# A change to a kernel

A Trainium2 kernel in raw Bass. Each change is traced through the code before it is run; then its result is given, and at the end why.

## The inputs

From the reference program:

~~~python
D_MODEL = 1024
BATCH = 1
SEQ = 512
DEPTH = 1
GLA_HEADS = 4
GLA_DK_HEAD = 64
GLA_DV_HEAD = 128
GLA_DK = GLA_HEADS * GLA_DK_HEAD
GLA_DV = GLA_HEADS * GLA_DV_HEAD
GLA_GATE_RANK = 16
GLA_GATE_TAU = 16.0
GLA_CHUNK = 64
SWA_Q_HEADS = 8
SWA_KV_HEADS = 2
SWA_HEAD_DIM = 64
SWA_WINDOW = 128
SWA_BLOCK = 128
SWA_Q_DIM = SWA_Q_HEADS * SWA_HEAD_DIM
SWA_KV_DIM = SWA_KV_HEADS * SWA_HEAD_DIM
POOL_GROUPS = 4
POOL_GROUP_DIM = 128
POOL_DIM = POOL_GROUPS * POOL_GROUP_DIM
POOL_WINDOWS = (2, 4, 8, 16)
N_BRANCHES = 3
D_FF = 2816
CONV_WIDTH = 3
RMS_EPS = 1e-6
SPLIT_SIZES = (GLA_DK, GLA_DK, GLA_DV, GLA_GATE_RANK, GLA_DV,
               SWA_Q_DIM, SWA_KV_DIM, SWA_KV_DIM,
               POOL_DIM,
               N_BRANCHES * D_MODEL)
N_IN = sum(SPLIT_SIZES)
SPLIT_POINTS = tuple(int(v) for v in np.cumsum(SPLIT_SIZES)[:-1])
DEPTH_2 = 2
CHUNK = 64
QBLOCK = 128
N_A = DEPTH_2 // 2
N_B = DEPTH_2 - N_A
FOX_HEADS = 16
FOX_HEAD_DIM = 64
MLA_HEADS = 16
CONV_W = 3
def setup_inputs(seed=0):
    out = dict(first_inputs(seed))
    for name, value in second_inputs(seed + 1).items():
        if name != "x":
            out[name + "_2"] = value
    return out
def setup_inputs(seed=0):
    import zlib
    import numpy as np
    out = dict(_drawn_inputs(seed))
    spreads = {}
    factors = {'gla_b_gate': 2.723,
     'swa_sinks': 6.131,
     'ffn_conv_b': 6.574,
     'fox_norm_2': 8.0,
     'kv_in_norm_2': 8.0,
     'kv_norm_2': 8.0,
     'mla_norm_2': 8.0,
     'q_norm_2': 8.0,
     'ffn_norm_2': 7.84,
     'ffn_conv_b_2': 8.0,
     'final_norm_2': 2.839}
    for name, (base, spread) in spreads.items():
        noise = np.random.default_rng([zlib.crc32(name.encode()), seed]).standard_normal(out[name].shape)
        drawn = base * np.exp(spread * noise) if base else spread * noise
        out[name] = __import__('jax').numpy.asarray(drawn.astype(out[name].dtype))
    for name, factor in factors.items():
        out[name] = (out[name] * factor).astype(out[name].dtype)
    return out
~~~

## The kernel

This version passes the check below. Parts that the changes do not touch are left out, as marked.

~~~python
from contextlib import ExitStack
import numpy as np
import concourse.bass as bass
from concourse import mybir
ALU = mybir.AluOpType
ACT = mybir.ActivationFunctionType
AX = mybir.AxisListType
F32 = mybir.dt.float32
F32R = mybir.dt.float32r
BF16 = mybir.dt.bfloat16
U8 = mybir.dt.uint8
P = 128
# ... lines 13 to 15 left out
KD = D // P
# ... lines 17 to 60 left out
def linear_plan():
    chunks = []
    def add(*parts):
# ... lines 64 to 69 left out
    def whole(group, blocks=KD):
        for first in range(0, blocks, BLOCKS):
            add((group, group, first, min(BLOCKS, blocks - first)))
    def tokens(groups, matrix, first, blocks):
        chunks.append([(group, matrix, first, blocks, 0) for group in groups])
    def ffn(f):
        if f == 0:
            for first in range(0, KD, 2):
                add(*((group, group, first, 2) for group in UP0_HEAD))
        for q in range(0 if f else 2, KF):
            whole(f"gate{f}.{q}")
            whole(f"val{f}.{q}")
        for j in range(KD):
            whole(f"down{f}.{j}", KF)
    for first in range(0, KD, 2):
        add(*((group, group, first, 2) for group in IN_HEAD))
# ... lines 86 to 93 left out
    for j in range(KD):
        whole(f"wout.{j}")
    ffn(0)
# ... lines 97 to 110 left out
    ffn(1)
# ... lines 112 to 115 left out
    add(("kn.0", "kn.0", 0, LORA_K), ("kn.1", "kn.1", 0, LORA_K))
# ... lines 117 to 129 left out
    for first in range(0, MLA_H, BLOCKS):
        for j in range(2):
            add((f"mlao.{j}", f"mlao.{j}", first, BLOCKS))
    for j in range(2, KD):
        whole(f"mlao.{j}", MLA_H)
    ffn(2)
    return chunks
CHUNK_PARTS, PARTS, DONE, FREED = [], {}, {}, []
_n = 0
for _chunk in linear_plan():
    for _group, _, _first, _blocks, _col in _chunk:
        _n += 1
        PARTS.setdefault(_group, []).append((len(CHUNK_PARTS), _first, _blocks, _col))
        DONE[_group] = _n
# ... lines 144 to 146 left out
DRAIN = {_group: _e + 1 for _e, _group in enumerate(sorted(DONE, key=DONE.get))}
def bank_table():
    bank, prior, last, turn = {}, {}, {}, 0
# ... lines 150 to 156 left out
        bank[group], prior[group] = b, last.get(b, 0)
        last[b] = DRAIN[group]
    return bank, prior
BANK, PRIOR = bank_table()
# ... lines 161 to 163 left out
for _name, _n in [("mixpre", 8), ("mixpost", 8), ("ffnpre0", 8), ("ffnpost", 8), ("fox", 8), ("ffnpre1", 8),
# ... lines 165 to 171 left out
for _name, _n in [("ident", P), ("ones", P), ("sel", FOX_H), ("whole", 1), ("rest", 1), ("eps", 1), ("one", 1), ("inv", 4 * PAD)]:
# ... lines 173 to 175 left out
def on_chip_model(nc, xT, weights, params, consts, masks16, masks8, gate_up, pool_w, rope, resets, outT):
    with ExitStack() as ctx:
# ... lines 178 to 198 left out
        X = keep("X", [P, KD, T])
# ... lines 200 to 204 left out
        RSTD = keep("RSTD", [P, T])
        sumsq_at = keep.at
        SUMSQ = keep("SUMSQ", [P, T])
        sq_at = keep.at
        SQ = keep("SQ", [P, 2, T])
# ... lines 210 to 272 left out
        FB = nc.alloc_sbuf_tensor_at("FB", [P, KD, T], F32, offset=hh_at)
        ffn = Region(arena)
        ACTH = ffn("ACTH", [P, KF, T], F32R)
        ACTL = ffn("ACTL", [P, KF, T], F32R)
        U = ffn("U", [P, 2, 2 + T])
        CV = ffn("CV", [P, 2, T])
# ... lines 279 to 336 left out
        assert max(r.at for r in (mix, tmp, ffn, fox, mla)) <= arena + ARENA
        ps = ctx.enter_context(nc.psum_tensor("ps", [P, 8, T], F32))
# ... lines 339 to 341 left out
        lin_done, drained = sem("lin_done"), sem("drained")
        h_hi, h_lo, sq_done, sumsq, cleared = sem("h_hi"), sem("h_lo"), sem("sq_done"), sem("sumsq"), sem("cleared")
        stat_done, ln_done, rstd_done, x_done = sem("stat_done"), sem("ln_done"), sem("rstd_done"), sem("x_done")
# ... lines 345 to 355 left out
        post_dve = sem("post_dve")
# ... lines 357 to 365 left out
        SQ_AT, HH_AT, STAT_AT = {}, {}, {}
        n_sq = n_hh = 0
        for k, (site, squares, tiles) in enumerate(
                [("mixpre", 8, 8), ("mixpost", 8, 0), ("ffnpre0", 8, 8), ("ffnpost", 8, 0), ("fox", 8, 8),
                 ("ffnpre1", 8, 8), ("kvin", 8, 8), ("kvn", 2, 0), ("mla", 0, 8), ("qn", 6, 0), ("ffnpre2", 8, 8),
                 ("final", 8, 0)]):
            SQ_AT[site], HH_AT[site] = n_sq, n_hh
            n_sq, n_hh = n_sq + squares, n_hh + tiles
        for k, site in enumerate(["mixpre", "mixpost", "ffnpre0", "ffnpost", "fox", "ffnpre1", "kvin", "kvn", "qn",
# ... lines 375 to 377 left out
        def par(name, at=0, n=1):
            return PAR[:, bass.ds(PARAM[name] + at, n)]
        def con(name, n=1, at=0):
            return CON[:, CONST[name] + at:CONST[name] + at + n]
        ident, ones = con("ident", P), con("ones", P)
        def tile(t, j):
            return t[:, bass.ds(j, 1), :].rearrange("p a n -> p (a n)")
# ... lines 385 to 395 left out
        def _(sp):
# ... lines 397 to 401 left out
            for n in range(KD // 2):
                sp.dma_start(X[:, 2 * n:2 * n + 2, :], xT[:, 2 * n:2 * n + 2, :]).then_inc(x_in[n], 16)
# ... lines 404 to 411 left out
            for c in range(RING, CHUNKS):
                sp.wait_ge(lin_done, FREED[c - RING])
# ... lines 414 to 417 left out
            for j in range(KD):
                sp.wait_ge(out_ready, j + 1)
                sp.dma_start(outT[:, j, :], X[:, j, :]).then_inc(out_done, 16)
# ... lines 421 to 429 left out
        def _(pe):
# ... lines 431 to 439 left out
            def part(name, at, hi, lo, ready=None, tiles=None):
                c, first, blocks, col = PARTS[name][at]
                begin, end = tiles or (first, first + blocks)
                if begin == 0:
                    bank_free(name)
                chunk_ready(c)
                slot, last = c % RING, at == len(PARTS[name]) - 1
                for k in range(begin, end):
                    n = k - first
                    w = slice(col + n * P, col + (n + 1) * P)
                    if ready:
                        pe.wait_ge(ready[0], ready[1] + k + 1)
                    mm = split_mm(ps[:, BANK[name], :], WHI[:, slot, w], WLO[:, slot, w], hi[k], lo[k],
                                  k == 0, last and n == blocks - 1)
                if end == first + blocks:
                    mm.then_inc(lin_done, 1)
            def group(name, hi, lo, ready=None):
                for at in range(len(PARTS[name])):
                    part(name, at, hi, lo, ready)
            def token_part(name, at, width, hi, lo, last, rows, ready=None):
                if at == 0:
                    bank_free(name)
                c, first, blocks, col = PARTS[name][at]
                chunk_ready(c)
                slot, per = c % RING, width // P
                for n, r in enumerate(rows):
                    o, q = ps[:, BANK[name], n * width:(n + 1) * width], slice(r * P, (r + 1) * P)
                    for m in range(blocks // per):
                        k, w = first // per + m, slice(col + m * width, col + (m + 1) * width)
                        if ready:
                            pe.wait_ge(ready[0], ready[1] + k + 1)
                        pe.matmul(o, hi[k][:, q], WHI[:, slot, w], start=k == 0, stop=False)
                        pe.matmul(o, lo[k][:, q], WHI[:, slot, w], start=False, stop=False)
                        mm = pe.matmul(o, hi[k][:, q], WLO[:, slot, w], start=False, stop=k == last - 1)
                mm.then_inc(lin_done, 1)
# ... lines 475 to 480 stand in the diff
                return h_lo, HH_AT[site]
            M_, CQ_, L_ = (as_tiles(MH), as_tiles(ML)), (as_tiles(CQH), as_tiles(CQL)), (as_tiles(LH), as_tiles(LL))
            FO_, MO_ = (as_tiles(FOH), as_tiles(FOL)), (as_tiles(MOH), as_tiles(MOL))
            branches = [(as_tiles(a), as_tiles(b)) for a, b in ((YGH, YGL), (YSH, YSL), (YPH, YPL))]
            def by_token_scale(site):
                pe.wait_ge(rstd_done, STAT_AT[site] + 1)
                for n in range(NT):
                    mm = pe.matmul(ps[:, 7, n:n + 1], RSTD[0:1, n * P:(n + 1) * P], CON[0:1, CONST["ones"]:CONST["ones"] + 1],
                                   start=True, stop=True)
                mm.then_inc(col_done, 1)
            def gla_scores(level):
                if level:
                    pe.wait_ge(g_lev, level)
                for pair in range(2):
                    if level:
                        pe.wait_ge(g_sel, 4 * (level - 1) + 2 * pair + 2)
                    for n in range(pair * 2, pair * 2 + 2):
                        for a in range(2):
                            for v in range(2):
                                rows = slice(v * 64, v * 64 + 64)
                                if level:
                                    at = slice(a * T + n * P, a * T + (n + 1) * P)
                                    k_, q_ = KT[rows, at], QT[rows, at]
                                else:
                                    k_, q_ = FT[rows, F_K + a, n * P:(n + 1) * P], FT[rows, F_Q + a, n * P:(n + 1) * P]
                                col = (n % 2 * 2 + a) * P
                                mm = pe.matmul(ps[:, 2 + 2 * v + pair, col:col + P], k_, q_, start=True, stop=True)
                    mm.then_inc(g_s, 1)
            def gla_turn_keys():
                pe.wait_ge(g_kd, 1)
                for n in range(NT):
                    pe.wait_ge(g_sel, NT * len(LEVELS) + n + 1)
                for n in range(NT):
# ... lines 514 to 540 left out
            def gla_sum(h):
# ... lines 542 to 544 left out
                pe.matmul(ps[:, 6, :], ones, SQ[:, h % 2, :], start=True, stop=True).then_inc(g_ss, 1)
# ... lines 546 to 598 left out
            stats("mixpre", 8)
# ... lines 600 to 648 left out
            branch(POOL, 2)
            swa_scores(0)
            gate(POOL, 4)
            gate(POOL, 5)
            swa_turn(0)
            branch(POOL, 3)
            swa_weigh(0)
            swa_scores(1)
            branch(POOL, 4)
            gate(POOL, 6)
            branch(POOL, 5)
            swa_turn(1)
            branch(POOL, 6)
            swa_weigh(1)
            swa_scores(2)
            gate(POOL, 7)
            gate(SWA, 0)
            swa_turn(2)
            branch(POOL, 7)
            swa_weigh(2)
            swa_scores(3)
            gate(SWA, 1)
            gate(SWA, 2)
            swa_turn(3)
            gate(SWA, 3)
            swa_weigh(3)
            gate(SWA, 4)
            for j in range(KD):
                if j >= 3:
                    gate(*((SWA, j + 2) if j < 6 else (GLA, j - 6)))
                branch(SWA, j)
            for j in range(KD):
                if j < 6:
                    gate(GLA, j + 2)
# ... lines 683 to 689 stand in the diff
                if f == 0:
                    for at in range(4):
                        for name in UP0_HEAD:
                            part(name, at, *h, by_tile(site))
                    stats(site, 8)
                for q in range(0 if f else 2, KF):
                    group(f"gate{f}.{q}", *h, by_tile(site) if q == 0 else None)
                    if q == 0:
                        stats(site, 8)
                    group(f"val{f}.{q}", *h)
# ... lines 700 to 706 stand in the diff
                        bank, col, length = ROWS[i]
                        own = ps[:, B + bank, col + i * P:col + (i + 1) * P]
                        for m, (q_, k_) in enumerate(pairs):
                            pe.matmul(ps[:, B + bank, col:col + length], q_[:, i * P:(i + 1) * P], k_[:, 0:length],
                                      start=m == 0, stop=False)
                        mm = pe.matmul(own, M16[:, 0:P], M16[:, full * P:(full + 1) * P], start=False, stop=True)
                    mm.then_inc(a_s, 1)
            def turn(n, B, probs):
                pe.wait_ge(a_p, n + 1)
                for bank, tiles in ((0, (0,)), (1, (1, 3)), (2, (2,))):
                    for j in tiles:
                        _, col, _ = COLS[j]
                        for i in range(j, NT):
                            rb, rc, _ = ROWS[i]
                            at = rb * T + rc + j * P
                            mm = pe.transpose(ps[:, B + bank, col + (i - j) * P:col + (i - j + 1) * P],
                                              probs[:, at:at + P], ident)
                    mm.then_inc(a_t, 1)
            def weigh(n, out, turned, values):
                pe.wait_ge(a_pt, n * 3 + 3)
                for j in range(NT):
                    bank, col, length = COLS[j]
                    mm = pe.matmul(out[:, j * P:T], values(j), turned[:, bank * T + col:bank * T + col + length],
                                   start=j == 0, stop=j == NT - 1)
                mm.then_inc(a_o, 1)
            for half in range(2):
                for at in range(NT):
                    for r in range(NT):
                        token_part(f"fv{half}.{r}", at, 512, *H, KD, (r,), None if half else by_tile("fox"))
                if half == 0:
                    stats("fox", 8)
                    group("foxf", *H)
                    by_token_scale("fox")
            def fox_scores(p, h):
# ... lines 741 to 790 left out
            ffn(1)
            group("ckv0", *H, by_tile("kvin"))
            stats("kvin", 8)
# ... lines 794 to 796 left out
            stats("kvn", 2)
# ... lines 798 to 800 left out
            for n in range(NT):
                mm = pe.matmul(ps[:, 7, n:n + 1], RSTDK[0:1, n * P:(n + 1) * P],
                               CON[0:1, CONST["ones"]:CONST["ones"] + 1], start=True, stop=True)
# ... lines 804 to 866 left out
            stats("qn", 6)
            group("qr.0", *CQ_, (lat_done, LORA_K))
            group("qn.0", *CQ_)
            group("qn.1", *CQ_)
            for p in range(MLA_H // 2 - 1):
                mla_pair(p)
            last_pair(MLA_H // 2 - 1)
            for j in range(2, KD):
                group(f"mlao.{j}", *MO_)
            ffn(2)
            stats("final", 8)
        @block.scalar
        def _(act):
            cast = [0]
            def casts(last):
                for c in range(cast[0], min(last + 1, CHUNKS)):
                    slot, cols = c % RING, chunk_cols(c)
                    act.wait_ge(w_in[slot], 16 * (c // RING + 1))
                    act.activation(WHI[:, slot, 0:cols], RAW[:, slot, 0:cols], ACT.Copy).then_inc(w_hi, 1)
                cast[0] = max(cast[0], last + 1)
            def apart():
                act.sem_inc(waited, 1)
            def product(name):
                act.wait_ge(drained, DRAIN[name])
            def root(site, n, target):
                at = STAT_AT[site]
                act.wait_ge(stat_done, at + 1)
                act.activation(target[:, :], ps[:, 7, :], ACT.Ln, bias=con("eps"), scale=1.0 / n).then_inc(ln_done, 1)
                act.wait_ge(ln_done, at + 1)
                act.activation(target[:, :], target[:, :], ACT.Exp, scale=-0.5).then_inc(rstd_done, 1)
            def square(j, slot, source, site):
                act.wait_ge(sumsq, j + (SQ_AT[site] + 1))
                apart()
                act.activation(SQ[:, slot, :], source, ACT.Square).then_inc(sq_done, 1)
            def h_tile(j, slot, gain, site, squares=True):
                apart()
# ... lines 903 to 908 stand in the diff
                        body(i * 2 + k, k)
            act.wait_ge(cleared, 1)
            act.activation(RSTD[:, 0:1], SUMSQ[:, 0:1], ACT.Square).then_inc(warm, 1)
            act.wait_ge(warm, 1)
            act.wait_ge(par_in, 16)
            for n in range(KD // 2):
                act.wait_ge(x_in[n], 16)
                for j in (2 * n, 2 * n + 1):
                    h_tile(j, j % 2, "mixpre", "mixpre", False)
                casts(n)
                for j in (2 * n, 2 * n + 1):
                    square(j, j % 2, tile(X, j), "mixpre")
            casts(chunk_of("v.0", 0))
            root("mixpre", D, RSTD)
            def gla_level(level):
                act.wait_ge(g_ex, level)
                act.activation(EX[:, :], EX[:, :], ACT.Exp).then_inc(g_dec, 1)
            casts(chunk_of("v.0", 2))
            act.wait_ge(g_z, 2)
            act.activation(GL[:, :], GZ[:, :], ACT.Abs).then_inc(g_act, 1)
            act.wait_ge(g_act, 1)
            act.activation(GL[:, :], GL[:, :], ACT.Exp, scale=-1.0).then_inc(g_act, 1)
            act.wait_ge(g_act, 2)
            act.activation(GL[:, :], GL[:, :], ACT.Ln, bias=con("one")).then_inc(g_act, 1)
            casts(chunk_of("pu0"))
            gla_level(1)
            casts(chunk_of("pu3"))
            gla_level(2)
            casts(chunk_of("sv"))
            gla_level(3)
            casts(chunk_of("sq0"))
            gla_level(4)
            casts(chunk_of("sq1"))
            gla_level(5)
# ... lines 943 to 952 left out
            def pool_hi(g):
                act.wait_ge(p_o, g + 1)
                act.activation(YPH[:, g, :], ps[:, 7, :], ACT.Copy, scale=par("pscale", g)).then_inc(p_hi, 1)
# ... lines 956 to 959 left out
            product("r3")
            act.activation(TR[:, :, :], FT[:, F_R:F_R + 4, :], ACT.Tanh, scale=0.5).then_inc(g_silu, 1)
            casts(chunk_of("r3") + RING)
            def head_square(h):
# ... lines 964 to 966 left out
                act.activation(SQ[:, h % 2, :], ps[:, 2 + h, :], ACT.Square).then_inc(g_sq, 1)
            def gate(b, j):
                n = GATE_AT[b, j]
                product(f"g{b}.{j}")
# ... lines 971 to 1007 left out
                act.activation(YSH[:, :, n * P:(n + 1) * P],
                               ps[:, 6, :].rearrange("p (g q) -> p g q", g=4), ACT.Copy).then_inc(s_hi, 1)
            swa_exp(0)
            gate(POOL, 4)
            gate(POOL, 5)
            swa_turned(0)
            casts(chunk_of("y2.3") + RING)
            swa_hi(0)
            swa_exp(1)
            casts(chunk_of("y2.4") + RING)
            gate(POOL, 6)
            casts(chunk_of("y2.5") + RING)
            swa_turned(1)
            casts(chunk_of("y2.6") + RING)
            swa_hi(1)
            swa_exp(2)
            gate(POOL, 7)
            gate(SWA, 0)
            swa_turned(2)
            casts(chunk_of("y2.7") + RING)
            swa_hi(2)
            swa_exp(3)
            gate(SWA, 1)
            gate(SWA, 2)
            swa_turned(3)
            gate(SWA, 3)
            swa_hi(3)
            gate(SWA, 4)
            casts(chunk_of("y1.2") + RING - 1)
            for j in range(3, KD):
                gate(*((SWA, j + 2) if j < 6 else (GLA, j - 6)))
                casts(chunk_of(f"y1.{j}") + RING - 1)
            for j in range(6):
                gate(GLA, j + 2)
# ... lines 1042 to 1049 stand in the diff
            casts(chunk_of("gate0.2"))
            root("ffnpre0", D, RSTD)
            def ffn(f, down_body):
                func = ACT.Gelu_apprx_tanh if f == 0 else ACT.Silu
                for q in range(KF):
                    act.wait_ge(acts, q + (KF * f + 1))
                    for m, name in enumerate((f"gate{f}.{q}", f"val{f}.{q}")):
                        at = q * 8 + 4 * m
                        casts(chunk_of(name) + 3)
                        product(name)
                        apart()
                        act.activation(CV[:, m, :], U[:, m, 2:2 + T], ACT.Identity, bias=par(f"conv{f}", at + 3),
                                       scale=par(f"conv{f}", at + 2)).then_inc(tap, 1)
                    act.wait_ge(conv_done, q + (KF * f + 1))
# ... lines 1064 to 1072 stand in the diff
            casts(chunk_of("foxf"))
            root("fox", D, RSTD)
            def softmax_exp(n, r, B, probs):
                for b, tiles in enumerate(BY_BANK):
                    act.wait_ge(a_m, n * 3 + (b + 1))
                    for i in tiles:
                        bank, col, length = ROWS[i]
                        last = act.activation(probs[:, bank * T + col:bank * T + col + length],
                                              ps[:, B + bank, col:col + length], ACT.Exp, bias=NM[:, r, i:i + 1],
                                              accum_out=SUM[:, r, i:i + 1])
                    last.then_inc(a_e, 1)
            def copy_turned(n, B, turned):
                for b, length in enumerate((T, T, 2 * P)):
                    act.wait_ge(a_t, n * 3 + (b + 1))
                    act.activation(turned[:, b * T:b * T + length], ps[:, B + b, 0:length], ACT.Copy).then_inc(a_pt, 1)
            casts(chunk_of("foxf") + 3)
            act.wait_ge(f_dve, 1)
            act.activation(FZ[:, 1, :], FZ[:, 0, :], ACT.Abs).then_inc(f_act, 1)
            act.wait_ge(f_act, 1)
            act.activation(FZ[:, 1, :], FZ[:, 1, :], ACT.Exp, scale=-1.0).then_inc(f_act, 1)
            act.wait_ge(f_act, 2)
            act.activation(FZ[:, 1, :], FZ[:, 1, :], ACT.Ln, bias=con("one")).then_inc(f_act, 1)
            casts(chunk_of("fv1.3") + 3)
            def stage_values(p, r):
                apart()
                act.activation(VST[:, r, :, :], FV[:, :, bass.ds(p * P, P)], ACT.Copy).then_inc(f_v, 1)
            def query_parts(p):
                product(f"fq.{p}")
                for h in range(2):
                    half = slice(64 * h, 64 * h + 64)
                    last = act.activation(QA[half, p % 2, h, :, :], QFULL[half, :].unsqueeze(1).broadcast_to([64, 2, T]),
                                          ACT.Copy)
                last.then_inc(fq_hi, 1)
            def key_parts(p):
                product(f"fk.{p}")
# ... lines 1108 to 1127 left out
            product("fv1.3")
# ... lines 1129 to 1133 left out
            for j in range(KD):
                casts(chunk_of(f"foxo.{j}") + 3)
                product(f"foxo.{j}")
                h_tile(j, j % 2, "ffnpre1", "ffnpre1")
            root("ffnpre1", D, RSTD)
            ffn(1, lambda j: h_tile(j, j % 2, "kvin", "kvin"))
            for j in range(6):
                h_tile(j, 0, "mla", "mla", False)
            root("kvin", D, RSTD)
# ... lines 1143 to 1145 left out
            for j in range(LORA_K):
                product(f"ckv{j}")
                act.activation(LH[:, j, :], CKV[:, j, :], ACT.Copy, scale=par("kvn", j)).then_inc(lat_hi, 1)
                square(j, (SQ_AT["kvn"] + j) % 2, CKV[:, j, :], "kvn")
            casts(chunk_of("dq.0") + 3)
            root("kvn", LORA_K * P, RSTDK)
            for j in range(QLORA_K):
                casts(chunk_of(f"dq.{j}") + 3)
                product(f"dq.{j}")
                act.activation(CQH[:, j, :], CQ[:, j, :], ACT.Copy, scale=par("qn", j)).then_inc(lat_hi, 1)
                square(j, (SQ_AT["qn"] + j) % 2, CQ[:, j, :], "qn")
            root("qn", QLORA_K * P, RSTD)
            def query_hi(n):
                product(f"qn.{n}")
                act.activation(QNH[:, n % 2, :], QNF[:, n % 2, :], ACT.Copy).then_inc(q_hi, 1)
            def key_hi(n):
                product(f"kn.{n}")
# ... lines 1163 to 1216 left out
            for j in range(KD):
                casts(chunk_of(f"mlao.{j}") + 3)
                product(f"mlao.{j}")
                h_tile(j, j % 2, "ffnpre2", "ffnpre2")
            root("ffnpre2", D, RSTD)
            ffn(2, lambda j: square(j, j % 2, tile(X, j), "final"))
            root("final", D, RSTD)
        @block.vector
        def _(dve):
            dve.sem_inc(sumsq, 2)
            dve.sem_inc(acts, 1)
            dve.sem_inc(f_y, 1)
            dve.sem_inc(m_y, 2)
            clears = [0]
            def mul(out, a, b):
                return dve.tensor_tensor(out, a, b, ALU.mult)
            def stt(out, a, scalar, b, op0, op1):
                return dve.scalar_tensor_tensor(out, a, scalar, b, op0, op1)
            def clear_sum(site):
                if STAT_AT[site]:
                    dve.wait_ge(stat_done, STAT_AT[site])
                dve.memset(SUMSQ[:, :], 0.0).then_inc(cleared, 1)
                dve.wait_ge(cleared, STAT_AT[site] + 1)
            def add_square(j, slot, site):
                dve.wait_ge(sq_done, j + (SQ_AT[site] + 1))
                dve.wait_ge(sumsq, j + (SQ_AT[site] + 2))
                dve.tensor_tensor(SUMSQ[:, :], SUMSQ[:, :], SQ[:, slot, :], ALU.add).then_inc(sumsq, 1)
            def lo_tile(j, gain, site):
                dve.wait_ge(h_hi, j + (HH_AT[site] + 1))
                hi, lo = H_OF.get(site, H)
                stt(lo[j], tile(X, j), par(gain, j), hi[j].bitcast(F32), ALU.mult, ALU.subtract).then_inc(h_lo, 1)
# ... lines 1248 to 1255 left out
            for n in range(KD // 2):
                dve.wait_ge(x_in[n], 16)
                for j in (2 * n, 2 * n + 1):
                    lo_tile(j, "mixpre", "mixpre")
                for j in (2 * n, 2 * n + 1):
                    add_square(j, j % 2, "mixpre")
# ... lines 1262 to 1265 left out
            def drain(name, out, factor=None):
                dve.wait_ge(lin_done, DONE[name])
                if factor is None:
                    mul(out, ps[:, BANK[name], :], RSTD[:, :]).then_inc(drained, 1)
                else:
                    stt(out, ps[:, BANK[name], :], factor, RSTD[:, :], ALU.mult, ALU.mult).then_inc(drained, 1)
            def drain_rows(name, out, r, rcol):
                dve.wait_ge(lin_done, DONE[name])
                dve.tensor_scalar(out, ps[:, BANK[name], :], rcol[:, r:r + 1], None, ALU.mult).then_inc(drained, 1)
# ... lines 1275 to 1278 left out
            def drain_by_token(name, out, rows, width, rcol):
                n = rows[1] - rows[0]
                dve.wait_ge(lin_done, DONE[name])
                mul(out, ps[:, BANK[name], :].rearrange("p (n w) -> p n w", n=n),
# ... lines 1283 to 1314 left out
            for a in range(2):
                dve.tensor_scalar(GZ[:, a * T:(a + 1) * T], ps[:, 2 + a, :], par("bgate", a), None, ALU.add
                                  ).then_inc(g_z, 1)
            dve.wait_ge(g_act, 3)
            stt(GZ[:, :], GZ[:, :], 0.0, GL[:, :], ALU.min, ALU.subtract).then_inc(g_dve, 1)
            dve.memset(ATT[:, :, :, :], 0.0)
            dve.wait_ge(g_dve, 1)
            dve.tensor_scalar(GL[:, :], GZ[:, :], 1.0 / 16, None, ALU.mult).then_inc(g_dve, 1)
            dve.wait_ge(g_dve, 2)
            dve.tensor_tensor_scan(BC[:, :], RESET[:, :], GL[:, :], 0.0, ALU.mult, ALU.add).then_inc(g_dve, 1)
# ... lines 1325 to 1365 left out
            for c in range(NCHUNK - 1):
                for a in range(2):
                    add = ps[:, 2 + 2 * a + c % 2, c // 2 * P:(c // 2 + 1) * P]
                    if c == 0:
                        ins = dve.tensor_copy(SALL[:, a, 1, :], add)
                    else:
                        dve.wait_ge(g_st, 2 * c - 1 + a)
                        ins = stt(SALL[:, a, c + 1, :], SALL[:, a, c, :], EBL[:, a, c:c + 1], add, ALU.mult, ALU.add)
# ... lines 1374 to 1376 left out
            def pool_diff(g):
# ... lines 1378 to 1382 left out
                while k < w:
                    steps(dve.tensor_tensor(b[:, PAD:], a[:, PAD:], a[:, PAD - k:PAD + T - k], ALU.add))
# ... lines 1385 to 1387 left out
                steps(stt(DIFF[:, g % 2, :], a[:, PAD:], 1.0 / w, u, ALU.mult, ALU.subtract))
                steps(mul(b[:, PAD:2 * PAD], a[:, PAD:2 * PAD], con("inv", PAD, g * PAD)))
                dve.tensor_tensor(DIFF[:, g % 2, 0:PAD], b[:, PAD:2 * PAD], u[:, 0:PAD], ALU.subtract).then_inc(p_d, 1)
            def pool_lo(g):
                dve.wait_ge(p_hi, g + 1)
                stt(YPL[:, g, :], ps[:, 7, :], par("pscale", g), YPH[:, g, :].bitcast(F32),
                    ALU.mult, ALU.subtract).then_inc(p_y, 1)
# ... lines 1395 to 1408 left out
            for h in range(GLA_H):
                last = stt(FT[:, F_R + h, :], TR[:, h, :], 1.0, FT[:, F_R + h, :], ALU.add, ALU.mult)
# ... lines 1411 to 1416 left out
            def weighted(b, j, target):
                n, y = GATE_AT[b, j], f"y{b}.{j}"
                dve.wait_ge(gated, n + 1)
                dve.wait_ge(lin_done, DONE[y])
                stt(target[:, :], ZG[n % GATES_KEPT][:, :], 1.0, ps[:, BANK[y], :], ALU.add, ALU.mult).then_inc(drained, 1)
                dve.wait_ge(drained, DRAIN[y])
            def branch(b, j):
                if b == POOL:
                    weighted(b, j, ACC[j])
                else:
                    weighted(b, j, BR)
                    merging(dve.tensor_tensor(ACC[j][:, :], ACC[j][:, :], BR[:, :], ALU.add))
                if b == GLA:
                    dve.tensor_scalar(tile(MH, j), ACC[j][:, :], 0.5, None, ALU.mult).then_inc(merged, 1)
                    dve.wait_ge(merged, j + 1)
                    stt(tile(ML, j), ACC[j][:, :], 0.5, tile(MH, j).bitcast(F32), ALU.mult, ALU.subtract
                        ).then_inc(merged_tiles, 1)
            def head_out(h):
# ... lines 1435 to 1439 left out
                norm(stt(GT[:, :], GT[:, :], par("gla", h), FT[:, F_R + h, :], ALU.mult, ALU.mult))
                norm(dve.tensor_scalar(YGH[:, h, :], GT[:, :], 0.5, None, ALU.mult))
                norm(stt(YGL[:, h, :], GT[:, :], 0.5, YGH[:, h, :].bitcast(F32), ALU.mult, ALU.subtract))
# ... lines 1443 to 1454 left out
            def swa_max(n):
                dve.wait_ge(s_s, n + 1)
                swa(dve.tensor_reduce(MX[:, :], ps[:, 2:6, :].rearrange("p b (v k) -> p (b v) k", v=2), AX.X, ALU.max))
                swa(dve.tensor_tensor(MX[:, :], MX[:, :], par("sink", 0, 8), ALU.max))
                dve.tensor_scalar(NMX[:, :], MX[:, :], -1.0, None, ALU.mult).then_inc(s_m, 1)
                dve.tensor_tensor(DS[:, :], par("sink", 0, 8), MX[:, :], ALU.subtract).then_inc(s_m, 1)
            def swa_normalise(n):
                dve.wait_ge(s_e, n + 1)
                swa(dve.tensor_tensor(DEN[:, :], SSUM[:, :], ES[:, :], ALU.add))
# ... lines 1464 to 1492 left out
            gate(SWA, 2)
            gate(SWA, 3)
            swa_lo(3)
            gate(SWA, 4)
            for j in range(KD):
                if j >= 3:
                    gate(*((SWA, j + 2) if j < 6 else (GLA, j - 6)))
                branch(SWA, j)
            for j in range(KD):
                if j < 6:
                    gate(GLA, j + 2)
                branch(GLA, j)
            def ffn(f):
                dve.memset(U[:, :, 0:2], 0.0)
                scale_known(f"ffnpre{f}")
                steps = Steps(dve, ffn_dve, KF * 5 * f)
                for q in range(KF):
                    for m, name in enumerate((f"gate{f}.{q}", f"val{f}.{q}")):
                        drain(name, U[:, m, 2:2 + T])
                    for m in range(2):
                        dve.wait_ge(tap, q * 2 + (2 * KF * f + m + 1))
                        at = q * 8 + 4 * m
                        steps(stt(CV[:, m, :], U[:, m, 1:1 + T], par(f"conv{f}", at + 1), CV[:, m, :],
                                  ALU.mult, ALU.add))
                        last = stt(CV[:, m, :], U[:, m, 0:T], par(f"conv{f}", at), CV[:, m, :], ALU.mult, ALU.add)
                        if m == 0:
                            last.then_inc(conv_done, 1)
                        else:
                            steps(last)
                    dve.wait_ge(act_done, q + (KF * f + 1))
                    steps(mul(CV[:, 1, :], CV[:, 0, :], CV[:, 1, :]))
                    hi, lo = ACTS[f]
                    steps(dve.tensor_scalar(hi[q], CV[:, 1, :], 1.0, None, ALU.mult))
# ... lines 1526 to 1543 stand in the diff
                    name = f"{stage}.{j}"
                    dve.wait_ge(lin_done, DONE[name])
                    dve.tensor_tensor(tile(X, j), tile(X, j), ps[:, BANK[name], :], ALU.add).then_inc(drained, 1)
                    if gain:
                        lo_tile(j, gain, site)
                    add_square(j, j % 2, site)
            def into_fb(stage, site):
                clear_sum(site)
# ... lines 1552 to 1559 stand in the diff
            into_fb("down0", "ffnpost")
            post_norm("ffnpost", "fox", KD)
            def row_maxima(n, r, B):
                for b, tiles in enumerate(BY_BANK):
                    dve.wait_ge(a_s, n * 3 + (b + 1))
                    for i in tiles:
                        bank, col, length = ROWS[i]
                        last = dve.tensor_reduce(NM[:, r, i:i + 1], ps[:, B + bank, col:col + length], AX.X, ALU.max,
                                                 negate=True)
                    last.then_inc(a_m, 1)
            def normalise(n, r, probs):
                dve.wait_ge(a_e, n * 3 + 3)
                dve.reciprocal(RS[:, r, :], SUM[:, r, :]).then_inc(a_rs, 1)
                dve.wait_ge(a_rs, n + 1)
                for i in range(NT):
                    bank, col, length = ROWS[i]
                    at = probs[:, bank * T + col:bank * T + col + length]
                    last = dve.tensor_scalar(at, at, RS[:, r, i:i + 1], None, ALU.mult)
                last.then_inc(a_p, 1)
            scale_known("fox")
            col_scale(2)
            for r in range(NT):
                drain_rows(f"fv0.{r}", FV[:, r, 0:512], r, RCOL)
            drain("foxf", FZ[:, 0, :])
            dve.wait_ge(drained, DRAIN["foxf"])
            dve.tensor_scalar(FZ[:, 0, :], FZ[:, 0, :], par("bfox"), None, ALU.add).then_inc(f_dve, 1)
            dve.memset(ONES[:, :], 1.0).then_inc(f_cum, 1)
            dve.wait_ge(f_cum, 1)
            for target, first, h in ((QA, 96, 0), (KA, 64, 0), (QA, 32, 1), (KA, 0, 1)):
                rows = slice(first, first + 32)
                dve.tensor_copy(target[rows, :, h, 0, :], ONES[rows, :].unsqueeze(1).broadcast_to([32, 2, T]))
            dve.wait_ge(f_act, 3)
            steps = Steps(dve, f_dve, 1)
            steps(stt(FZ[:, 1, :], FZ[:, 0, :], 0.0, FZ[:, 1, :], ALU.min, ALU.subtract))
            steps(dve.tensor_tensor_scan(CUM[:, :], ONES[:, :], FZ[:, 1, :], 0.0, ALU.mult, ALU.add))
# ... lines 1595 to 1597 left out
            cum(dve.tensor_scalar(CUM[:, :], CUMH[:, :].bitcast(F32), con("whole"), None, ALU.mult))
            cum(stt(CUM[:, :], CUML[:, :].bitcast(F32), con("rest"), CUM[:, :], ALU.mult, ALU.add))
# ... lines 1600 to 1602 left out
            def decay(p, target, rows):
                for h in range(2):
                    s = slice(rows[h], rows[h] + 32)
                    last = dve.tensor_scalar(target[s, p % 2, h, 0, :], CUM[s, :],
                                             CON[s, bass.ds(p * 2 + (CONST["sel"] + h), 1)], None, ALU.mult)
# ... lines 1608 to 1652 left out
            ffn(1)
            into_x("down1", "kvin", "kvin")
            for j in range(6):
                lo_tile(j, "mla", "mla")
# ... lines 1657 to 1659 left out
            for j in range(6, KD):
                lo_tile(j, "mla", "mla")
            drain("ckv1", CKV[:, 1, :])
            for j in range(LORA_K):
                dve.wait_ge(lat_hi, j + 1)
                stt(LL[:, j, :], CKV[:, j, :], par("kvn", j), LH[:, j, :].bitcast(F32), ALU.mult, ALU.subtract
                    ).then_inc(lat_done, 1)
                add_square(j, j % 2, "kvn")
# ... lines 1668 to 1679 left out
            dve.tensor_tensor(KRF[:, :], KRS[:, :], RT[:, :], ALU.add).then_inc(m_rot, 1)
# ... lines 1681 to 1685 left out
            def latent_lo(j):
                dve.wait_ge(lat_hi, LORA_K + j + 1)
                stt(CQL[:, j, :], CQ[:, j, :], par("qn", j), CQH[:, j, :].bitcast(F32), ALU.mult, ALU.subtract
                    ).then_inc(lat_done, 1)
                add_square(j, j % 2, "qn")
# ... lines 1691 to 1701 left out
            def drain_k(n):
                name = f"kn.{n}"
                dve.wait_ge(lin_done, DONE[name])
                mul(KNF[:, n % 2, :], ps[:, BANK[name], :], RSTDK[:, :]).then_inc(drained, 1)
# ... lines 1706 to 1716 left out
            def rotated(p):
                dve.tensor_tensor(RT[:, :], TURNED[:, :], RT[:, :], ALU.add).then_inc(m_rot, 1)
# ... lines 1719 to 1774 left out
            ffn(2)
            into_x("down2", "final", None)
            scale_known("final")
            each_tile(lambda j, k: stt(tile(X, j), tile(X, j), par("final", j), RSTD[:, :], ALU.mult, ALU.mult
# ... lines 1779 to 1782 left out
def weight_chunks(i):
# ... lines 1784 to 1807 left out
    for j in range(KD):
# ... lines 1809 to 1811 left out
        put(f"wout.{j}", i["w_out"][0], j * P)
# ... lines 1813 to 1816 left out
    for f, (up, down) in enumerate([(i["ffn_w_up"][0], i["ffn_w_down"][0]), (i["w_ffn_in_2"][0], i["w_ffn_out_2"][0]),
# ... lines 1818 to 1821 left out
        for j in range(KD):
            put(f"down{f}.{j}", down, j * P)
# ... lines 1824 to 1846 left out
def small_parameters(i):
# ... lines 1848 to 1851 left out
    for name, source in [("mixpre", i["norm_mix_pre"]), ("mixpost", i["norm_mix_post"]),
                         ("ffnpre0", i["norm_ffn_pre"]), ("ffnpost", i["norm_ffn_post"]), ("fox", i["fox_norm_2"]),
# ... lines 1854 to 1866 left out
def constants():
    con = np.zeros((P, NCONST), np.float32)
    con[:, CONST["ident"]:CONST["ident"] + P] = np.eye(P)
    con[:, CONST["ones"]:CONST["ones"] + P] = 1
# ... lines 1871 to 1920 left out
~~~

## The check

Each version is built for the chip and then run in the instruction-level simulator with its race detector on. The run must end, and the outputs must be finite and agree with the reference within bounds. A version can fail by a data race, a semaphore race, a deadlock, NaN or inf, wrong values, a read of memory that it has not written, or a refusal by the build. The simulator fills memory that was never written with NaN and refuses most reads of bytes that still belong to an earlier tile.

## Change 1, to the kernel above

~~~diff
--- before.py
+++ after.py
@@ -475,6 +475,11 @@
             def stats(site, n):
                 pe.wait_ge(sumsq, SQ_AT[site] + n + 2)
                 pe.matmul(ps[:, 7, :], ones, SUMSQ[:, :], start=True, stop=True).then_inc(stat_done, 1)
+            def stats_in_two(site, n):
+                pe.wait_ge(sumsq, SQ_AT[site] + n + 1)
+                pe.matmul(ps[:, 7, :], ones, SUMSQ[:, :], start=True, stop=False)
+                pe.wait_ge(sq_done, SQ_AT[site] + n)
+                pe.matmul(ps[:, 7, :], ones, SQ[:, (n - 1) % 2, :], start=False, stop=True).then_inc(stat_done, 1)
             def h_ready(site):
                 pe.wait_ge(h_lo, HH_AT[site] + KD)
             def by_tile(site):
@@ -683,7 +688,7 @@
                 branch(GLA, j)
             for j in range(KD):
                 group(f"wout.{j}", *M_, (merged_tiles, 0) if j == 0 else None)
-            stats("mixpost", 8)
+            stats_in_two("mixpost", 8)
             def ffn(f):
                 site = f"ffnpre{f}"
                 h = H_OF.get(site, H)
@@ -700,7 +705,7 @@
                 for j in range(KD):
                     group(f"down{f}.{j}", *ACTS[f], (acts, 1 + KF * f) if j == 0 else None)
             ffn(0)
-            stats("ffnpost", 8)
+            stats_in_two("ffnpost", 8)
             def causal_scores(B, pairs, full):
                 for tiles in BY_BANK:
                     for i in tiles:
@@ -903,6 +908,13 @@
                 act.activation(H_OF.get(site, H)[0][j], tile(X, j), ACT.Copy, scale=par(gain, j)).then_inc(h_hi, 1)
                 if squares:
                     square(j, slot, tile(X, j), site)
+            def fb_square(stage, j, site):
+                if j < KD - 1:
+                    product(f"{stage}.{j}")
+                    square(j, j % 2, tile(FB, j), site)
+                else:
+                    act.wait_ge(lin_done, DONE[f"{stage}.{j}"])
+                    square(j, j % 2, ps[:, BANK[f"{stage}.{j}"], :], site)
             def each_tile(body, n=KD):
                 for i in range(0, n // 2):
                     for k in range(2):
@@ -1042,8 +1054,7 @@
                 casts(chunk_of(f"y0.{j}") + RING - 1)
             for j in range(KD):
                 casts(chunk_of(f"wout.{j}") + 3)
-                product(f"wout.{j}")
-                square(j, j % 2, tile(FB, j), "mixpost")
+                fb_square("wout", j, "mixpost")
             root("mixpost", D, RSTD)
             casts(chunk_of("gate0.0"))
             each_tile(lambda j, k: (act.wait_ge(x_done, j + 1), h_tile(j, k, "ffnpre0", "ffnpre0")))
@@ -1064,9 +1075,10 @@
                     act.activation(CV[:, 0, :], CV[:, 0, :], func).then_inc(act_done, 1)
                 for j in range(KD):
                     casts(chunk_of(f"down{f}.{j}") + 3)
-                    product(f"down{f}.{j}")
+                    if f:
+                        product(f"down{f}.{j}")
                     down_body(j)
-            ffn(0, lambda j: square(j, j % 2, tile(FB, j), "ffnpost"))
+            ffn(0, lambda j: fb_square("down0", j, "ffnpost"))
             root("ffnpost", D, RSTD)
             casts(chunk_of("fv0.0"))
             each_tile(lambda j, k: (act.wait_ge(x_done, j + (KD + 1)), h_tile(j, k, "fox", "fox")))
@@ -1526,18 +1538,23 @@
                     dve.tensor_tensor(lo[q], CV[:, 1, :], hi[q].bitcast(F32), ALU.subtract).then_inc(acts, 1)
             def post_norm(site, nxt, done):
                 scale_known(site)
+                dve.sem_inc(sumsq, 1)
+                def scaled(j):
+                    stt(tile(FB, j), tile(FB, j), par(site, j), RSTD[:, :], ALU.mult, ALU.mult).then_inc(post_dve, 1)
+                def added(j):
+                    dve.wait_ge(post_dve, j + (done + 1))
+                    dve.tensor_tensor(tile(X, j), tile(X, j), tile(FB, j), ALU.add).then_inc(x_done, 1)
+                scaled(0)
+                added(0)
+                scaled(1)
                 clear_sum(nxt)
-                gain = {"mixpost": "mixpost", "ffnpost": "ffnpost"}[site]
-                for i in range(0, KD // 2):
-                    for k in range(2):
-                        j = i * 2 + k
-                        stt(tile(FB, j), tile(FB, j), par(gain, j), RSTD[:, :], ALU.mult, ALU.mult).then_inc(post_dve, 1)
-                        dve.wait_ge(post_dve, j + (done + 1))
-                        dve.tensor_tensor(tile(X, j), tile(X, j), tile(FB, j), ALU.add).then_inc(x_done, 1)
-                    for k in range(2):
-                        j = i * 2 + k
-                        lo_tile(j, nxt, nxt)
-                        add_square(j, k, nxt)
+                for j in range(KD):
+                    lo_tile(j, nxt, nxt)
+                    if j + 1 < KD:
+                        added(j + 1)
+                    if j + 2 < KD:
+                        scaled(j + 2)
+                    add_square(j, j % 2, nxt)
             def into_x(stage, site, gain):
                 clear_sum(site)
                 for j in range(KD):
@@ -1552,8 +1569,11 @@
                 for j in range(KD):
                     name = f"{stage}.{j}"
                     dve.wait_ge(lin_done, DONE[name])
+                    if j == KD - 1:
+                        dve.wait_ge(sq_done, SQ_AT[site] + KD)
                     dve.tensor_scalar(tile(FB, j), ps[:, BANK[name], :], 1.0, None, ALU.mult).then_inc(drained, 1)
-                    add_square(j, j % 2, site)
+                    if j < KD - 1:
+                        add_square(j, j % 2, site)
             into_fb("wout", "mixpost")
             post_norm("mixpost", "ffnpre0", 0)
             ffn(0)
~~~

### Trace

1. Hunks in order.
 - PE, new `stats_in_two`: waits on `sumsq` and `sq_done`, two matmuls into bank 7, reads SUMSQ and one SQ slot, one `stat_done`.
 - PE: used for `mixpost` and for `ffnpost`.
 - ACT, new `fb_square`: tiles 0 to 6 as before; tile 7 waits on `lin_done` and squares straight from the PSUM bank.
 - ACT: used for `wout` and for `down0`; `product(f"down{f}.{j}")` kept only for f = 1, 2.
 - DVE `post_norm`: one `sem_inc(sumsq, 1)`, later `clear_sum`, new order of `scaled`, `added`, `lo_tile`, `add_square`.
 - DVE `into_fb`: at j = 7 an extra wait on `sq_done`, and no `add_square`.

2. Count of `sumsq`. Let S = `SQ_AT[site]`. The kernel starts it at 2, and each earlier site adds its squares, so the site begins at S+2. `add_square` for j = 0 to 6 raises it to S+9. `stats_in_two` with n = 8 waits for S+9, which is exactly the seventh add. Its second wait is `sq_done` >= S+8, the eighth square. The compensating `dve.sem_inc(sumsq, 1)` gives S+10, and the next site's base is S+8, so that site again starts at base+2. The missing add is made good for both calls.

3. Can that `sem_inc` come too early and satisfy a wait meant for another increment? It follows `scale_known(site)`, whose body is not shown; by its use it covers RSTD being ready. RSTD is ready only after `root`, after `stat_done`, after both PE waits. PE's S+9 wait is thus behind it. ACT's wait for the next site's square 0 is base+1 = S+9, already met by the seventh add; its slot 0 was last read by add 6, which gave that value. Square 1 needs base+2 = S+10, the `sem_inc` itself; slot 1 was last read by the second stats matmul, finished before `stat_done`. Slot reuse is ordered.

4. Which slot does PE read? `(n - 1) % 2` is 1, and `fb_square` writes tile 7 with `j % 2` = 1. That square waits `sumsq` >= 7+S+1 = S+8, reached by add 5, the last reader of slot 1. The value matches, and `gla_sum` already feeds `ones` and an SQ slot to a matmul, so the operands are legal.

5. Accumulation in bank 7: the first matmul has `start=True, stop=False`, the second `start=False, stop=True`, with only a wait between them on PE. The Trainium skill's PSUM page says the flagged first matmul clears the bank's bits and a later unflagged one adds where they are set. No other group starts in bank 7 in between, so the result is the sum over SUMSQ plus the eighth square.

6. Could `BANK["wout.7"]` be 7? Stats now writes bank 7 possibly before DVE drains that group. `bank_table` is partly left out. Yet `group("ckv0", ...)` is followed by `stats("kvin", 8)` while ckv0 still awaits RSTD, and `UP0_HEAD` groups are not yet drained when `stats(site, 8)` runs. These uses are consistent with bank 7 kept for statistics, with all projection groups elsewhere.

7. PSUM access to the wout.7 bank. ACT reads after `act.wait_ge(lin_done, DONE[...])`. DVE would read the same bank on the same `lin_done`, and the Trainium skill's PSUM page warns that ScalarE and VectorE reads of one bank collide. The line `dve.wait_ge(sq_done, SQ_AT[site] + KD)` places DVE after the ACT read is complete. PE reuses the bank only through `bank_free`, on `drained`, which DVE raises after that. No two engines meet in the bank.

8. Does the new wait cycle? DVE at j = 7 needs square 7; that needs lin_done and S+8, given by add 5. Add 6 needs square 6, which needs `drained` of tile 6, raised just before it, and S+7. PE's wout.7 needs an earlier drain of its bank and its weight chunk. ACT `casts` keep their position. There is no cycle.

9. Removed wait: ACT no longer waits for the drain of tile 7, so nothing on that path proves FB[7] written. Who reads FB[7]? Only `scaled(7)` on DVE, at loop trip j = 5. Before it DVE has passed `dve.wait_ge(post_dve, j + (done + 1))` for scaled 0 to 6, each issued after the FB[7] write. The Trainium skill says VectorE's queue is strict FIFO, and that the next op, when held, starts after its predecessor empties; it also warns that a bare same-engine read-after-write needs a semaphore or an intervening op. Here there are both many ops and semaphore waits on later DVE completions, and the code elsewhere signals a run of ops by the last alone (`last.then_inc(a_m, 1)`). FB[0] to FB[6] were observed through `drained`, the square and `sq_done`.

10. `post_norm` run by hand, base B for the next site.
 - Start: scaled 0, `post_dve` = done+1; added 0 waits done+1, `x_done` 1; scaled 1, done+2.
 - `clear_sum` waits on `stat_done` and then on its own `cleared`.
 - Trip 0: `lo_tile(0)` needs ACT's tile 0, given by `x_done` 1. `added(1)` waits done+2, met. scaled 2. `add_square(0)` needs `sq_done` B+1 and `sumsq` B+2, both available; it gives B+3.
 - Trip 1: ACT's h_tile 1 needs `x_done` 2, from trip 0; square 1 needs B+2. Added 2, scaled 3, add 1 gives B+4.
 - Trip 4: added 5 waits done+6, scaled 6, add 4 gives B+7.
 - Trip 7: only `lo_tile(7)` and add 7, giving B+10, what `stats(site, 8)` asks.
 ACT never needs an `x_done` that DVE delivers after waiting for ACT.

11. FB lies at `hh_at`, so it may alias the hi tiles. Does the new order let ACT write a tile still needed as FB? ACT writes hi[j] after `x_done` reaches j+1, that is, after `added(j)` has read FB[j]. `scaled(j + 2)` writes another tile. With equal tile layouts this holds; the layout declaration of H is left out, but both orders keep the same per-tile guard.

12. X and SUMSQ: `added(j+1)` writes X tile j+1 while ACT reads tile j, disjoint. SUMSQ is cleared after PE's stats matmul and before the first add. RSTD is now written by `root` perhaps before tile 7 drains, but `into_fb` does not read RSTD.

13. The gain: `par(site, j)` equals the removed dictionary's identity lookup. For `ffn(1)` and `ffn(2)`, `if f:` retains `product`; for f = 0, `fb_square` waits itself. `post_dve` in the second call starts at `done` = KD, matching 8 earlier increments.

14. Weighing: no fault was found. The riskiest new access is ACT's read of the wout.7 and down0.7 bank beside DVE's drain, closed by `dve.wait_ge(sq_done, SQ_AT[site] + KD)`; next is the FB[7] reread, closed by the `post_dve` waits. What remains open is the hidden `bank_table` and `scale_known`. The forecast is that the version should pass.

Verdict before the run: it passes the check (chance of passing: 88 in 100).

### Result

The version passed the check.

## Why change 1 passed

A near version failed with a data race:

~~~text
PsumBankConflict: PSUM bank conflict (core 0): Activation READ(ps) and the earlier DVE READ(ps) both use PSUM bank 0, partitions 0-31, and nothing orders them: the earlier instruction is DVE instruction #300 and engine Activation is only synchronized with DVE instructions through #298.
Prior Instruction I-16233 : DVE TensorScalarPtr wait:S[lin_done]>=103 out=[dt.float32@FB_120_set+3584:[[4096, 128], [1, 512]]] in=[dt.float32@ps_set:[[4096, 128], [1, 512]], 1] op0=AluOpType.mult reverse0=False op1=AluOpType.bypass reverse1=False apply_transpose=False is_tensor_scalar_addr=False is_scalar_tensor_tensor=False is_tensor_tensor_scan=False negate_second_output=False  update:S[drained]++1
[cut]
~~~

From that version to this one:

~~~diff
--- before.py
+++ after.py
@@ -1570,4 +1570,6 @@
                     name = f"{stage}.{j}"
                     dve.wait_ge(lin_done, DONE[name])
+                    if j == KD - 1:
+                        dve.wait_ge(sq_done, SQ_AT[site] + KD)
                     dve.tensor_scalar(tile(FB, j), ps[:, BANK[name], :], 1.0, None, ALU.mult).then_inc(drained, 1)
                     if j < KD - 1:
~~~

The likeliest place to break was the PSUM bank of tile 7, which two engines now read. `fb_square` gives ACT `act.wait_ge(lin_done, DONE[f"{stage}.{j}"])` before it squares `ps[:, BANK[f"{stage}.{j}"], :]`, and DVE drains the same bank on the same `lin_done` value.

The line that keeps it right is `dve.wait_ge(sq_done, SQ_AT[site] + KD)`. Square 7 makes that count the eighth of the site, so DVE's drain starts only after ACT's read is complete.

The near version lacks only this wait with its `if`. Its message names an Activation read and an earlier DVE read of bank 0 with nothing ordering them. The DVE instruction waits on `lin_done`, writes FB at offset 3584 = 7 × 512, tile 7, and raises `drained`. ACT is synchronised only through DVE #298, while the drain is #300. Whether the stage is `wout` or `down0` is not stated.

The rule is in the message and on the Trainium skill's PSUM page, which says that a ScalarE read with a VectorE read of one bank and quadrant collides, reads against reads included. Before the change, ACT squared FB after `product(...)`, so it did not read this bank.

On a chip. No chip run of this version is shown, and a pass in the simulator leaves that open.

The trace in hindsight. The forecast was right, and step 7 decided it by naming the collision and its line.

Step 9 is false in "Only `scaled(7)` on DVE": `added(7)` reads FB[7] too, after waiting `post_dve` >= done+8.

Step 10 is false in "ACT never needs an `x_done` that DVE delivers after waiting for ACT": ACT's tile 2 needs the third `x_done`, which `added(2)` gives after `lo_tile(1)` has waited on `h_hi`. No cycle follows, since ACT's tile 1 needs only the second.

Steps 3, 6, 7, 11 and 14 lean on the partly left-out `bank_table` and on the left-out `bank_free`, H layout and `scale_known`. The message shows bank 0 for the conflicting drain, so that group was not in bank 7; the pass shows no fault from the others in the simulator.

To carry over. When a change lets a second engine read a PSUM bank on the same completion count as the first, look for a wait that orders the two reads, since ScalarE and VectorE reads of one bank and quadrant collide.
